# A change to a kernel

A Trainium2 kernel in Tile for eight cores. Each change is traced through the code before it is run; then its result is given, and at the end why.

## The inputs

From the reference program:

~~~python
D_MODEL = 1024
BATCH = 1
SEQ = 512
DEPTH = 2
N_EVEN = (DEPTH + 1) // 2
N_ODD = DEPTH // 2
GRID_W = 64
MLA_HEADS = 8
MLA_Q_LORA = 256
MLA_KV_LORA = 128
MLA_NOPE = 64
MLA_ROPE = 32
MLA_V = 64
MLA_QBLOCK = 128
ROPE_THETA = 10000.0
NA_HEADS = 8
NA_HEAD_DIM = 64
NA_WIN_H = 8
NA_WIN_W = 16
NA_WIDTH = NA_HEADS * NA_HEAD_DIM
RET_HEADS = 4
RET_QK_DIM = 128
RET_V_DIM = 128
RET_CHUNK = 128
RET_QK_W = RET_HEADS * RET_QK_DIM
RET_V_W = RET_HEADS * RET_V_DIM
HY_WIDTH = 512
HY_EMB_DIM = 33
HY_FILTER_HIDDEN = 64
HY_FAST_DECAY = 0.3
HY_SLOW_DECAY = 1.5
HY_TARGET = 1e-2
D_FF = 2816
SHORT_CONV = 3
EPS = 1e-6
A_IN = MLA_Q_LORA + MLA_KV_LORA + MLA_ROPE + 3 * NA_WIDTH
A_OUT = MLA_HEADS * MLA_V + NA_WIDTH
C_IN = 2 * RET_QK_W + 2 * RET_V_W + 3 * HY_WIDTH
C_OUT = RET_V_W + HY_WIDTH
kernel_name = 'hybrid_mla_natten_retnet_hyena_encoder'
~~~

The reference program's inputs, by name, type and shape, before any split over the cores:

~~~text
x: bfloat16 [1, 512, 1024]
mix_pre_norm: bfloat16 [2, 1024]
mix_post_norm: bfloat16 [2, 1024]
ffn_pre_norm: bfloat16 [2, 1024]
ffn_post_norm: bfloat16 [2, 1024]
ffn_w_gate: bfloat16 [2, 1024, 2816]
ffn_w_up: bfloat16 [2, 1024, 2816]
ffn_conv: bfloat16 [2, 3, 2816]
ffn_w_down: bfloat16 [2, 2816, 1024]
a_w_in: bfloat16 [1, 1024, 1952]
a_q_norm: bfloat16 [1, 256]
a_w_q_up: bfloat16 [1, 256, 768]
a_kv_norm: bfloat16 [1, 128]
a_w_kv_up: bfloat16 [1, 128, 1024]
a_rpb: bfloat16 [1, 8, 15, 31]
a_w_out: bfloat16 [1, 1024, 1024]
c_w_in: bfloat16 [1, 1024, 3584]
c_decay_fwd: bfloat16 [1, 4]
c_decay_bwd: bfloat16 [1, 4]
c_short_conv: bfloat16 [1, 3, 1536]
c_filt_w1: bfloat16 [1, 33, 64]
c_filt_b1: bfloat16 [1, 64]
c_filt_w2: bfloat16 [1, 64, 64]
c_filt_b2: bfloat16 [1, 64]
c_filt_w3: bfloat16 [1, 64, 64]
c_filt_b3: bfloat16 [1, 64]
c_filt_w4: bfloat16 [1, 64, 1024]
c_filt_freq: bfloat16 [1, 64]
c_hy_bias: bfloat16 [1, 512]
c_w_out: bfloat16 [1, 1024, 1024]
~~~

## The kernel

This version passes the check below.

~~~python
import math
import numpy as np
import ml_dtypes
import concourse.bass as bass
from concourse import mybir
BF = mybir.dt.bfloat16
F32 = mybir.dt.float32
AF = mybir.ActivationFunctionType
OP = mybir.AluOpType
AX = mybir.AxisListType
G8 = [list(range(8))]
ALL = ("core_a", "core_b", "hbm")
EPS = 1e-6
NEG = -1e30
NLE = "natural_log_exp_and_others"
def input_shard_spec():
    return {
        "x": (None, ALL, None),
        "ffn_w_gate": (None, None, ALL),
        "ffn_w_up": (None, None, ALL),
        "ffn_conv": (None, None, ALL),
        "ffn_w_down": (None, ALL, None),
        "a_rpb": (None, ALL, None, None),
        "c_hy_bias": (None, ALL),
        "c_decay_fwd": (None, ("core_a", "core_b")),
        "c_decay_bwd": (None, ("core_a", "core_b")),
    }
def _bf(a):
    return np.ascontiguousarray(np.asarray(a, dtype=np.float32).astype(ml_dtypes.bfloat16))
def _rope(length, dim):
    inv = 10000.0 ** (-np.arange(0, dim, 2, dtype=np.float64) / dim)
    ang = np.arange(length, dtype=np.float64)[:, None] * inv[None, :]
    return np.cos(ang).T, np.sin(ang).T
def _tables():
    t = {}
    t["ident"] = _bf(np.eye(128))
    t["jj"] = _bf(np.eye(128)[::-1])
    perm = np.zeros((128, 128))
    for p in range(128):
        perm[(p + 64) % 128, p] = 1.0
    t["perm"] = _bf(perm)
    sel = np.zeros((128, 128))
    for i in range(64):
        for j in range(64):
            if i % 32 == j % 32:
                sel[64 + i, 64 + j] = 1.0
    t["sel"] = _bf(sel)
    c, s = _rope(512, 32)
    tq = np.ones((128, 512))
    tq[64:80], tq[80:96] = c, c
    tq[96:112], tq[112:128] = -s, s
    t["tq"] = np.ascontiguousarray(tq.astype(np.float32))
    t["cmp"] = _bf(np.arange(128)[None, :] - np.arange(128)[:, None])
    c, s = _rope(512, 128)
    t["rcos"] = _bf(np.concatenate([c, c]))
    t["rsin"] = _bf(np.concatenate([s, -s]))
    m = np.full((8, 16, 3, 32), NEG)
    for kind, (c0, kc0) in enumerate(((0, 0), (16, 8), (48, 32))):
        for cr in range(16):
            st = min(max(c0 + 15 - cr - 8, 0), 48) - kc0
            m[:, cr, kind, max(st, 0):st + 16] = 0.0
    t["nmask"] = _bf(m.reshape(128, 3, 32))
    f = np.arange(512)
    ph = 2 * np.pi * np.outer(f + 0.5, f + 0.5) / 1024.0
    t["dc"] = _bf(np.cos(ph).reshape(4, 128, 512).transpose(1, 0, 2))
    t["ds"] = _bf(np.sin(ph).reshape(4, 128, 512).transpose(1, 0, 2))
    th = np.pi * (f + 0.5) / 1024.0
    cs = np.stack([np.cos(th), np.sin(th), -np.sin(th)]) / 512.0
    t["hphase"] = np.ascontiguousarray(cs.reshape(3, 4, 128).transpose(2, 0, 1)).astype(np.float32)
    tt = (np.arange(512, dtype=np.float32) / np.float32(511)).astype(np.float32)
    w = (2.0 * math.pi * np.arange(512, dtype=np.float32) / 512).astype(np.float32)
    fb = np.linspace(1e-4, 15, 16, dtype=np.float32)
    fw = (fb[None, :] * w[:, None]).astype(np.float32)
    z = np.concatenate([tt[:, None], np.cos(fw), -np.sin(fw)], axis=-1).astype(np.float32)
    zh = z.T.astype(ml_dtypes.bfloat16)
    zl = (z.T - zh.astype(np.float32)).astype(ml_dtypes.bfloat16)
    t["zt"] = np.ascontiguousarray(np.stack([zh, zl], axis=1))
    deltas = np.linspace(math.log(1e-2) / 1.5, math.log(1e-2) / 0.3, 512, dtype=np.float32)
    win = np.exp(-tt[:, None] * np.abs(deltas)[None, :]).astype(np.float32)
    wb = win.copy()
    wb[0] = 0.0
    wt = np.zeros((8, 128, 4, 128), np.float32)
    for i in range(8):
        wt[i, :, :, 0:64] = win[:, 64 * i:64 * i + 64].reshape(4, 128, 64).transpose(1, 0, 2)
        wt[i, :, :, 64:128] = wb[:, 64 * i:64 * i + 64].reshape(4, 128, 64).transpose(1, 0, 2)
    t["hwin"] = wt.reshape(8 * 128, 512)
    return t
def kernel(tc, ins, outs):
    nc = tc.nc
    out = outs[0]
    V, S, PE, GP, SY = nc.vector, nc.scalar, nc.tensor, nc.gpsimd, nc.sync
    tabs = {k: nc.inline_tensor(v, name="tb_" + k) for k, v in _tables().items()}
    rpbpad = nc.dram_tensor("rpbpad", [15, 64], BF)
    with tc.sbuf_pool(name="sb", bufs=1) as sb, tc.sbuf_pool(name="wk", bufs=2) as wk, \
            tc.psum_pool(name="ps", bufs=8) as pp, \
            nc.allow_non_contiguous_dma(reason="small vectors"), \
            tc.manual_schedule(engines={mybir.EngineType.Activation, mybir.EngineType.DVE, mybir.EngineType.PE, mybir.EngineType.Pool}):
        def st(shape, dt, name):
            return sb.tile(shape, dt, name=name)
        def wt_(shape, dt, tag, bufs=None):
            return wk.tile(shape, dt, name=tag, tag=tag) if bufs is None else wk.tile(shape, dt, name=tag, tag=tag, bufs=bufs)
        def tf():
            return wk.tile([128, 512], F32, name="tf", tag="tf", bufs=6)
        def tb():
            return wk.tile([128, 512], BF, name="tb", tag="tb", bufs=10)
        def x4(shape, dt=BF):
            return wk.tile(shape, dt, name="x4", tag="x4", bufs=5)
        def ps(shape=(128, 512), dt=F32):
            return pp.tile(list(shape), dt, name="ps", tag="ps")
        def cst(key, shape, dt=BF, eng=None, name=None):
            t = st(shape, dt, "c_" + key)
            src = tabs[key]
            n = len(src.shape)
            (eng or SY).dma_start(out=t[:], in_=src[tuple([slice(None)] * n)])
            return t
        ones = st([128, 128], BF, "ones")
        V.memset(ones[:], 1.0)
        wz = st([128, 512], BF, "wz")
        V.memset(wz[:], 0.0)
        epst = st([128, 1], F32, "epst")
        V.memset(epst[:], EPS)
        S.preload_act_table_set(NLE)
        xr = wt_([64, 1024], BF, "rall", bufs=1)
        SY.dma_start(out=xr[:], in_=ins["x"][0])
        grow = st([16, 128], BF, "grow")
        GP.dma_start(out=grow[:], in_=ins["mix_pre_norm"].rearrange("l (k p) -> (l k) p", p=128))
        ident = cst("ident", [128, 128])
        zt = st([33, 2, 512], BF, "c_zt")
        S.dma_start(out=zt[:], in_=tabs["zt"][:, :, :])
        fw = [st([33, 64], BF, "fw1"), st([64, 64], BF, "fw2"), st([64, 64], BF, "fw3")]
        S.dma_start(out=fw[0][:], in_=ins["c_filt_w1"][0])
        wa = wt_([128, 8, 448], BF, "win", bufs=1)
        awin = ins["a_w_in"][0].rearrange("(k p) n -> p k n", p=128)
        for k in range(0, 8, 4):
            SY.dma_start(out=wa[:, k:k + 4, 0:416], in_=awin[:, k:k + 4, 0:416])
        pid = SY.partition_id()
        wq = wt_([128, 2, 8, 128], BF, "snd1", bufs=1)
        wqr = x4([128, 2, 768])
        SY.dma_start(out=wqr[:], in_=ins["a_w_q_up"][0].rearrange("(k p) n -> p k n", p=128))
        tq = st([128, 64], F32, "tq")
        SY.dma_start(out=tq[:], in_=tabs["tq"][:, bass.ds(pid * 64, 64)])
        sel = cst("sel", [128, 128])
        wkv = wt_([128, 1024], BF, "snd2", bufs=1)
        SY.dma_start(out=wkv[:], in_=ins["a_w_kv_up"][0])
        wna = wt_([128, 8, 192], BF, "snd0", bufs=1)
        for j in range(3):
            SY.dma_start(out=wna[:, :, 64 * j:64 + 64 * j], in_=awin[:, :, bass.ds(pid * 64 + (416 + 512 * j), 64)])
        rz = st([15, 64], BF, "rz")
        GP.memset(rz[:], 0.0)
        GP.dma_start(out=rz[:, 16:47], in_=ins["a_rpb"][0, 0])
        fb = []
        for j in range(3):
            fb.append(st([64, 1], F32, f"fb{j}"))
        GP.dma_start(out=fb[0][:], in_=ins["c_filt_b1"].rearrange("o n -> n o"))
        ffr = st([64, 1], F32, "ffr")
        GP.dma_start(out=ffr[:], in_=ins["c_filt_freq"].rearrange("o n -> n o"))
        nmask = cst("nmask", [128, 3, 32], eng=GP)
        GP.dma_start(out=rpbpad[:, :], in_=rz[:])
        gqk = st([128, 3], F32, "gqk")
        GP.dma_start(out=gqk[:, 0:2], in_=ins["a_q_norm"][0].rearrange("(k p) -> p k", p=128))
        GP.dma_start(out=gqk[:, 2:3], in_=ins["a_kv_norm"][0].rearrange("(k p) -> p k", p=128))
        jj = st([128, 128], BF, "c_jj")
        GP.dma_start(out=jj[:], in_=tabs["jj"][:, :])
        GP.dma_start(out=fb[1][:], in_=ins["c_filt_b2"].rearrange("o n -> n o"))
        GP.dma_start(out=fb[2][:], in_=ins["c_filt_b3"].rearrange("o n -> n o"))
        growb = st([48, 128], BF, "growb")
        vm = st([128, 4, 64], BF, "vm")
        vn = st([128, 7, 128], BF, "vn")
        GP.memset(vn[:, :, 0:64], 1.0)
        def after(dma, inst):
            tc.add_manual_dep(dma.ins, inst.ins.name, mybir.DependencyInfo(mybir.DependencyClass.Sync, mybir.DependencyReason.DATA), reason="load order")
        wo, wg, wu, wd = [], [], [], []
        def load_wo(name, key, dep):
            w = sb.tile([128, 8, 1024], BF, name=name, tag=name)
            for h in range(2):
                after(SY.dma_start(out=w[h * 64:h * 64 + 64], in_=ins[key][0, h * 512:(h + 1) * 512, :].rearrange("(r p) n -> p r n", p=64)), dep)
            wo.append(w)
        def load_gu(l, dep):
            g = wt_([128, 8, 352], BF, "wg", bufs=1)
            after(SY.dma_start(out=g[:], in_=ins["ffn_w_gate"][l].rearrange("(k p) n -> p k n", p=128)), dep)
            u = wt_([128, 8, 352], BF, "wu", bufs=1)
            after(SY.dma_start(out=u[:], in_=ins["ffn_w_up"][l].rearrange("(k p) n -> p k n", p=128)), dep)
            wg.append(g), wu.append(u)
        def load_d(l, dep):
            d = wt_([128, 3, 1024], BF, "wd", bufs=1)
            after(SY.dma_start(out=d[:, 0:2, :], in_=ins["ffn_w_down"][l, 0:256, :].rearrange("(k p) n -> p k n", p=128)), dep)
            after(SY.dma_start(out=d[0:96, 2, :], in_=ins["ffn_w_down"][l, 256:352, :]), dep)
            wd.append(d)
        def act_table(x):
            i = S.preload_act_table_set(x)
            return i
        def evac(i, o, src):
            if i % 2:
                S.copy(o, src)
            else:
                V.tensor_copy(o, src)
        gT = st([128, 64], F32, "gT")
        def warm(n):
            p = ps()
            for _ in range(n):
                PE.matmul(p[:], lhsT=ones[:], rhs=wz[:], start=True, stop=True)
        def gain(n, l, a=0, b=8):
            o = n * 16 + l * 8
            return gT[:, o + a:o + b].unsqueeze(2).to_broadcast([128, b - a, 64])
        def v3(t):
            return t[:].rearrange("p (k t) -> p k t", k=8)
        def sqt():
            return wt_([128, 512], BF, "sq")
        def rfrom(sq, extra=()):
            pr = ps((128, 64))
            for k in range(8):
                PE.matmul(pr[:], lhsT=ones[:], rhs=sq[:, k * 64:(k + 1) * 64], start=k == 0, stop=k == 7)
            for x in extra:
                x()
            r = wt_([128, 64], F32, "rstd")
            S.activation(r[:], pr[:], AF.Ln, bias=epst[:], scale=1.0 / 1024)
            S.activation(r[:], r[:], AF.Exp, scale=-0.5)
            return r
        def bc4(r):
            return r[:].unsqueeze(1).to_broadcast([128, 4, 64])
        HALF = [(slice(0, 4), slice(0, 256)), (slice(4, 8), slice(256, 512))]
        def gather(xg, r, mid):
            h = wt_([128, 512], BF, "hown")
            hall = [wt_([128, 8, 256], BF, f"hall{i}", bufs=1) for i in range(2)]
            with tc.collective(replica_groups=G8, shared_outs=[t[:] for t in hall], sems=2) as cc:
                incs = []
                for i, (ks, cs) in enumerate(HALF):
                    hinst[0] = V.tensor_tensor(v3(h)[:, ks], v3(xg)[:, ks], bc4(r), OP.mult)
                    incs.append(cc.remote_dma_broadcast_einops(hall[i][:], h[:, cs], remote_sem=cc.sems[i], repeat="R p f -> S p R f"))
                mid()
                for i in range(2):
                    cc.wait_inc(cc.sems[i], incs[i], acquire=[hall[i][:]])
            return hall
        hinst = [None]
        gT2 = st([128, 24], F32, "gT2")
        nxt = {(1, 0): 0, (3, 0): 1, (1, 1): 2}
        def part(m, sq, mg, n, l, a, b):
            S.activation(sq[:, a * 64:b * 64], m, AF.Square)
            m3 = m.rearrange("p (k t) -> p k t", t=64)
            if mg[1] is not None:
                o = nxt[(n, l)] * 8
                V.tensor_tensor(v3(mg[1])[:, a:b], m3, gT2[:, o + a:o + b].unsqueeze(2).to_broadcast([128, b - a, 64]), OP.mult)
            V.tensor_tensor(v3(mg[0])[:, a:b], m3, gain(n, l, a, b), OP.mult)
        def xgain(E, xT, n, l):
            xg = wt_([128, 512], F32, "xg", bufs=1)
            E.tensor_tensor(v3(xg), v3(xT), gain(n, l), OP.mult)
            return xg
        def renorm(sq, mgs, xT, xg, gnext, mid=None):
            mg, mgg = mgs
            r = rfrom(sq)
            if mid:
                mid()
            xn = wt_([128, 512], F32, "xres")
            sq2 = sqt()
            h = wt_([128, 512], BF, "hown")
            hall = [wt_([128, 8, 256], BF, f"hall{i}", bufs=1) for i in range(2)]
            rall = wt_([128, 8, 64], F32, "rall", bufs=1)
            with tc.collective(replica_groups=G8, shared_outs=[t[:] for t in hall + [rall]], sems=3) as cc:
                incs = []
                for ks, cs in HALF:
                    V.tensor_tensor(v3(mgg)[:, ks], v3(mgg)[:, ks], bc4(r), OP.mult)
                for i, (ks, cs) in enumerate(HALF):
                    V.tensor_tensor(h[:, cs], mgg[:, cs], xg[:, cs], OP.add)
                    incs.append(cc.remote_dma_broadcast_einops(hall[i][:], h[:, cs], remote_sem=cc.sems[i], repeat="R p f -> S p R f"))
                for ks, cs in HALF:
                    V.tensor_tensor(v3(mg)[:, ks], v3(mg)[:, ks], bc4(r), OP.mult)
                for ks, cs in HALF:
                    V.tensor_tensor(xn[:, cs], mg[:, cs], xT[:, cs], OP.add)
                    S.activation(sq2[:, cs], xn[:, cs], AF.Square)
                r2 = rfrom(sq2)
                cc.wait_inc(cc.sems[0], incs[0], acquire=[hall[0][:]])
                incs.append(cc.remote_dma_broadcast_einops(rall[:], r2[:], remote_sem=cc.sems[2], repeat="R p f -> S p R f"))
                for i, t in enumerate([hall[1], rall]):
                    cc.wait_inc(cc.sems[i + 1], incs[i + 1], acquire=[t[:]])
            xgn = xgain(GP, xn, *gnext) if gnext else None
            return xn, xgn, hall, rall[:].rearrange("p r t -> p (r t)")
        def a2a(src, name):
            F = src.shape[2]
            d = x4([128, 8, F]) if F > 64 else wt_([128, 8, F], BF, "a2a64")
            with tc.collective(replica_groups=G8, shared_outs=[d[:]], sems=1) as cc:
                (rc,) = cc.sems
                inc = cc.remote_dma_broadcast_einops(d[:], src[:], remote_sem=rc, rearrange="R p S f -> S p R f")
                cc.wait_inc(rc, inc, acquire=[d[:]])
            return d
        def outproj(oT, w, n, l, mid=None):
            oa = a2a(oT, "oa")
            sq, mg = sqt(), (tf(), tf())
            for h in range(2):
                m = ps((128, 256))
                for dd in range(4):
                    dt = 4 * h + dd
                    for r in range(8):
                        i_ = PE.matmul(m[:, dd * 64:(dd + 1) * 64], lhsT=w[:, r, dt * 128:(dt + 1) * 128], rhs=oa[:, r, :], start=r == 0, stop=r == 7)
                part(m[:], sq, mg, n, l, 4 * h, 4 * h + 4)
            return sq, mg
        pfirst = [None]
        def rk(hall, k):
            return hall[k // 4][:].rearrange("p r (k t) -> p r k t", k=4)[:, :, k % 4, :]
        def proj(hall, w, *cols):
            out_ = [ps() for _ in cols]
            for h in range(2):
                for p, (c0, n) in zip(out_, cols):
                    for k in range(4 * h, 4 * h + 4):
                        i = PE.matmul(p[0:n, :], lhsT=w[:, k, c0:c0 + n], rhs=rk(hall, k), start=k == 0, stop=k == 7)
                        if k == 4:
                            pfirst[0] = i
            return out_ if len(cols) > 1 else out_[0]
        CT = [(0, 128), (128, 128), (256, 96)]
        def conv(E, t, gn, cs, l):
            n = CT[t][1]
            g, c = gn[t], cs[t]
            if E is GP:
                for j, (do, di) in ((0, (slice(1, 512), slice(0, 511))), (2, (slice(0, 511), slice(1, 512)))):
                    d = wt_([128, 512], BF, "ctap", bufs=2)
                    S.activation(d[0:n, :], g[0:n, :], AF.Copy, scale=cw[0:n, t, 3 * l + j:3 * l + j + 1])
                    GP.tensor_tensor(c[0:n, do], c[0:n, do], d[0:n, di], OP.add)
                return
            E.scalar_tensor_tensor(c[0:n, 1:512], g[0:n, 0:511], cw[0:n, t, 3 * l:3 * l + 1], c[0:n, 1:512], OP.mult, OP.add)
            E.scalar_tensor_tensor(c[0:n, 0:511], g[0:n, 1:512], cw[0:n, t, 3 * l + 2:3 * l + 3], c[0:n, 0:511], OP.mult, OP.add)
        def ffn(hall, rv_, l, mid=None, mid3=None, mid2=None, loads=None):
            cs, ge, aa = [], [], []
            gs = proj(hall, wg[l], CT[0], CT[1])
            if loads:
                loads(pfirst[0])
            gs.append(proj(hall, wg[l], CT[2]))
            gn = []
            for t, (c0, n) in enumerate(CT):
                g = tb()
                V.tensor_tensor(g[0:n, :], gs[t][0:n, :], rv_[0:n, :], OP.mult)
                c = tf()
                S.activation(c[0:n, :], g[0:n, :], AF.Copy, scale=cw[0:n, t, 3 * l + 1:3 * l + 2])
                gn.append(g), cs.append(c)
                if t == 1 and mid2:
                    mid2()
                if t:
                    conv(V, t - 1, gn, cs, l)
            S.preload_act_table(AF.Gelu_apprx_tanh)
            conv(V, 2, gn, cs, l)
            for t, (c0, n) in enumerate(CT):
                e = wt_([128, 512], BF, "gelu", bufs=3)
                S.activation(e[0:n, :], cs[t][0:n, :], AF.Gelu_apprx_tanh)
                (V if t == 2 else GP).tensor_tensor(e[0:n, :], e[0:n, :], rv_[0:n, :], OP.mult)
                ge.append(e)
            act_table(NLE)
            if mid3:
                mid3()
            for t, (c0, n) in enumerate(CT):
                u = proj(hall, wu[l], (c0, n))
                a = wt_([128, 512], BF, "act", bufs=3)
                V.tensor_tensor(a[0:n, :], ge[t][0:n, :], u[0:n, :], OP.mult)
                aa.append(a)
            if mid:
                mid()
            pieces = ((0, 1, 2), (3, 4, 5), (6,), (7,))
            dst = [x4([128, 8, 64 * len(d)]) if len(d) > 1 else wt_([128, 8, 64], BF, "a2a64") for d in pieces]
            with tc.collective(replica_groups=G8, shared_outs=[d[:] for d in dst], sems=4) as cc:
                incs = []
                for i, dts in enumerate(pieces):
                    snd = wt_([128, 8, 64 * len(dts)], BF, f"snd{i}", bufs=1)
                    pd = [ps() for _ in dts]
                    for ts in ((0, 1), (2,)) if i == 0 else ((0, 1, 2),):
                        for p, dt in zip(pd, dts):
                            for t in ts:
                                n = CT[t][1]
                                PE.matmul(p[:], lhsT=wd[l][0:n, t, dt * 128:(dt + 1) * 128], rhs=aa[t][0:n, :], start=t == 0, stop=t == 2)
                    for dd, p in enumerate(pd):
                        evac(dd if i < 2 else i, snd[:, :, dd * 64:(dd + 1) * 64], p[:].rearrange("p (s t) -> p s t", s=8))
                    incs.append(cc.remote_dma_broadcast_einops(dst[i][:], snd[:], remote_sem=cc.sems[i], rearrange="R p S f -> S p R f"))
                for i in range(4):
                    cc.wait_inc(cc.sems[i], incs[i], acquire=[dst[i][:]])
            return dst
        def fsum(dst, l):
            sq, mg = sqt(), (tf(), None if l else tf())
            c = 0
            for d in dst:
                w = d.shape[2]
                f = ps((128, w))
                for r in range(8):
                    PE.matmul(f[:], lhsT=ident[:], rhs=d[:, r, :], start=r == 0, stop=r == 7)
                part(f[:], sq, mg, 3, l, c // 64, (c + w) // 64)
                c += w
            return sq, mg
        warm(5)
        px = ps((128, 8, 64), BF)
        for k in range(8):
            PE.transpose(px[:, k, :], xr[:, k * 128:(k + 1) * 128], ident[0:64, 0:64])
        pxf = px[:].rearrange("p k t -> p (k t)")
        fa = [None]
        hcur = [None]
        def farg(j, lazy=False):
            p = ps((64, 512))
            for n in range(2):
                PE.matmul(p[:], lhsT=fw[j][:], rhs=zt[:, n, :] if j == 0 else hcur[0][n][:], start=n == 0, stop=n == 1)
            a = wt_([64, 512], F32, "fa", bufs=1)
            kk = wt_([64, 512], F32, "fk", bufs=1)
            first = lambda: V.tensor_scalar(a[:], p[:], fb[j][:, 0:1], ffr[:, 0:1], OP.add, OP.mult)
            if not lazy:
                first()
            fa[0] = a
            def rest(E, i0=0, i1=4):
                ops = [lambda: E.tensor_scalar(kk[:], a[:], 1.0 / (2 * math.pi), 12582912.0, OP.mult, OP.add),
                       lambda: E.tensor_scalar(kk[:], kk[:], 12582912.0, -2 * math.pi, OP.subtract, OP.mult),
                       lambda: E.tensor_tensor(a[:], a[:], kk[:], OP.add),
                       lambda: E.tensor_scalar(a[:], a[:], 3.1415925, -3.1415925, OP.min, OP.max)]
                if lazy and i0 == 0:
                    first()
                for o in ops[i0:i1]:
                    o()
            return rest
        def fsin(j, split=False):
            a = fa[0]
            hi = tb()[0:64, :]
            hcur[0] = [hi]
            if j == 2:
                S.activation(hi[:], a[:], AF.Sin)
                return
            full = wt_([64, 512], F32, "fk", bufs=1)
            S.activation(full[:], a[:], AF.Sin)
            lo = tb()[0:64, :]
            hcur[0].append(lo)
            def hilo():
                V.tensor_copy(hi[:], full[:])
                V.tensor_tensor(lo[:], full[:], hi[:], OP.subtract)
            if split:
                return hilo
            hilo()
        warm(1)
        x0 = wt_([128, 512], F32, "xres")
        pg = ps((128, 16), BF)
        PE.transpose(pg[:], grow[:], ident[0:16, 0:16])
        frest = farg(0, True)
        sq0 = sqt()
        S.activation(sq0[:], pxf, AF.Square)
        r0 = rfrom(sq0, [lambda: S.copy(x0[:], pxf)])
        warm(2)
        V.tensor_copy(gT[:, 0:16], pg[:])
        xg0 = tf()
        V.tensor_tensor(v3(xg0), px[:], gain(0, 0), OP.mult)
        xsp = st([128, 8, 2, 64], BF, "xsp")
        V.tensor_copy(xsp[:, :, 0, :], v3(xg0))
        V.tensor_tensor(xsp[:, :, 1, :], v3(xg0), xsp[:, :, 0, :], OP.subtract)
        ttr = st([128, 8, 48], BF, "ttr")
        ttm = st([128, 3, 2, 8, 16], BF, "ttm")
        def ttr_load(E, r):
            E.dma_start(out=ttr[r * 16:r * 16 + 16], in_=bass.AP(rpbpad, 64 * r, [[1, 16], [64, 8], [1, 48]]))
        def na_tables():
            for r in range(1, 8, 2):
                ttr_load(GP, r)
        for r in range(0, 8, 2):
            ttr_load(SY, r)
        GP.tensor_copy(wq[:, :, :, 0:96], wqr[:].rearrange("p k (h n) -> p k h n", h=8))
        hall = gather(xg0, r0, na_tables)
        S.copy(wa[:, :, 416:432], wa[:, :, 400:416])
        S.copy(wa[:, :, 432:448], wa[:, :, 384:400])
        S.copy(wq[:, :, :, 96:112], wqr[:].rearrange("p k (h n) -> p k h n", h=8)[:, :, :, 80:96])
        S.copy(wq[:, :, :, 112:128], wqr[:].rearrange("p k (h n) -> p k h n", h=8)[:, :, :, 64:80])
        oq = wt_([128, 2, 128], BF, "dmid", bufs=1)
        V.memset(oq[:, 0, :], 1.0 / 256)
        V.memset(oq[:, 1, :], 1.0 / 128)
        pay = x4([128, 8, 5, 64])
        hinst[0] = V.memset(pay[0:64, :, 4, :], 0.0)
        for j in range(1, 3):
            SY.dma_start(out=fw[j][:], in_=ins[f"c_filt_w{j+1}"][0])
        frest(V, 0, 2)
        pcl = ps((128, 4, 64))
        for kh, js in ((0, (0, 1, 2)), (4, (0, 1)), (0, (3,)), (4, (3,)), (4, (2,))):
            for e in range(2):
                for j in js:
                    lo, n = (64, 64) if j == 3 else (0, 128)
                    for k in range(kh, kh + 4):
                        PE.matmul(pcl[lo:128, j], lhsT=wa[:, k, 128 * j:128 * j + n], rhs=xsp[:, k, e, :], start=k + e + j == 0, stop=k + e == 8 and j == 2)
        pqk, pnv = ps(), ps()
        def nproj(h, w):
            p, c0, n = ((pqk, 0, 128), (pnv, 128, 64))[w]
            for k in range(4 * h, 4 * h + 4):
                PE.matmul(p[0:n, :], lhsT=wna[:, k, c0:c0 + n], rhs=rk(hall, k), start=k == 0, stop=k == 7)
        cl = st([128, 4, 64], F32, "cl")
        for lo, j0, j1 in ((0, 0, 3), (64, 3, 4)):
            V.tensor_tensor(cl[lo:128, j0:j1], pcl[lo:128, j0:j1], r0[lo:128, :].unsqueeze(1).to_broadcast([128 - lo, j1 - j0, 64]), OP.mult)
        clq = st([128, 3, 64], BF, "clq")
        S.activation(clq[:], cl[:, 0:3], AF.Square)
        prq = ps((128, 3, 64))
        for o in range(2):
            for k in range(2):
                PE.matmul(prq[:, o, :], lhsT=oq[:, 0, :], rhs=clq[:, k, :], start=k == 0, stop=k == 1)
        PE.matmul(prq[:, 2, :], lhsT=oq[:, 1, :], rhs=clq[:, 2, :], start=True, stop=True)
        warm(3)
        rqk = st([128, 3, 64], F32, "rqk")
        S.activation(rqk[:], prq[:], AF.Ln, bias=epst[:])
        S.activation(rqk[:], rqk[:], AF.Exp, scale=-0.5)
        krf = st([128, 64], F32, "krf")
        krs = st([128, 2, 64], BF, "krs")
        V.tensor_tensor(krf[64:128], cl[64:128, 3, :], tq[64:128, :], OP.mult)
        V.tensor_copy(krs[64:128, 0], krf[64:128])
        V.tensor_tensor(krs[64:128, 1], krf[64:128], krs[64:128, 0], OP.subtract)
        pkr = ps((128, 64))
        for e in range(2):
            PE.matmul(pkr[:], lhsT=sel[64:128, :], rhs=krs[64:128, e, :], start=e == 0, stop=e == 1)
        clg = st([128, 3, 64], F32, "clg")
        V.tensor_tensor(clg[:], cl[:, 0:3], gqk[:].unsqueeze(2).to_broadcast([128, 3, 64]), OP.mult)
        cn = st([128, 3, 64], F32, "cn")
        V.tensor_tensor(cn[:], clg[:], rqk[:], OP.mult)
        cs_ = st([128, 2, 3, 64], BF, "cs")
        V.tensor_copy(cs_[:, 0], cn[:])
        V.tensor_tensor(cs_[:, 1], cn[:], cs_[:, 0], OP.subtract)
        krp = st([128, 2, 64], BF, "krp")
        V.tensor_copy(krp[64:128, 0], pkr[64:128, :])
        V.tensor_tensor(krp[64:128, 1], pkr[64:128, :], krp[64:128, 0], OP.subtract)
        for e in range(2):
            S.copy(pay[64:128, :, 2 + e, :], krp[64:128, e, :].unsqueeze(1).to_broadcast([64, 8, 64]))
        warm(2)
        pq = [ps((128, 4, 64)) for _ in range(2)]
        for h in range(8):
            n = 0
            for e in range(2):
                for k in range(2):
                    PE.matmul(pq[h // 4][:, h % 4, :], lhsT=wq[:, k, h, :], rhs=cs_[:, e, k, :], start=n == 0, stop=n == 3)
                    n += 1
        pkv = ps((128, 8, 64))
        for h in range(8):
            for e in range(2):
                PE.matmul(pkv[:, h, :], lhsT=wkv[:, 128 * h:128 * h + 128], rhs=cs_[:, e, 2, :], start=e == 0, stop=e == 1)
        sc = 96.0 ** -0.5
        qf = tf()
        qf3 = qf[:].rearrange("p (h t) -> p h t", h=8)
        for g in range(2):
            hs = slice(4 * g, 4 * g + 4)
            V.scalar_tensor_tensor(qf3[:, hs], pq[g][:], sc, tq[:].unsqueeze(1).to_broadcast([128, 4, 64]), OP.mult, OP.mult)
            S.copy(pay[:, hs, 0, :], qf3[:, hs])
        S.copy(pay[0:64, :, 2, :], pkv[0:64])
        for g in range(2):
            hs = slice(4 * g, 4 * g + 4)
            V.tensor_tensor(pay[:, hs, 1, :], qf3[:, hs], pay[:, hs, 0, :], OP.subtract)
        S.copy(pay[64:128, :, 4, :], pkv[64:128])
        gate0 = V.tensor_tensor(pay[0:64, :, 3, :], pkv[0:64], pay[0:64, :, 2, :], OP.subtract)
        frest(V, 2, 4)
        for h in range(2):
            nproj(h, 0)
            nproj(h, 1)
        qkv = x4([128, 8, 5, 64])
        dec = st([128, 2], F32, "dec")
        with tc.collective(replica_groups=G8, shared_outs=[qkv[:]], sems=1) as cc:
            (rc,) = cc.sems
            inc = cc.remote_dma_broadcast_einops(qkv[:].rearrange("p r c t -> p r (c t)"), pay[:].rearrange("p r c t -> p r (c t)"), remote_sem=rc, rearrange="R p S f -> S p R f")
            for kind in range(3):
                j0 = 16 - 8 * kind
                GP.tensor_tensor(ttm[:, kind], ttr[:, :, j0:j0 + 32].rearrange("p a (h b) -> p h a b", h=2),
                                 nmask[:, kind, :].rearrange("p (h b) -> p h b", h=2).unsqueeze(2).to_broadcast([128, 2, 8, 16]), OP.add)
            GP.dma_start(out=dec[:, 0:1], in_=ins["c_decay_fwd"][:, :].to_broadcast([128, 1]))
            cc.wait_inc(rc, inc, acquire=[qkv[:]])
        act_table("silu_and_others")
        hilo = fsin(0, True)
        nk = tb()
        V.tensor_copy(nk[0:64, :], pqk[64:128, :])
        nq = tb()
        gate3 = S.mul(nq[0:64, :].rearrange("p (b r c) -> p b r c", b=4, r=8), pqk[0:64, :].rearrange("p (r b c) -> p b r c", r=8, b=4), 0.125)
        nk3 = nk[0:64, :].rearrange("p (r c) -> p r c", r=8)
        nv = st([64, 7, 8, 16], BF, "nv")
        pn3 = pnv[0:64, :].rearrange("p (r c) -> p r c", r=8)
        ql = wt_([128, 4, 2, 128], BF, "dmid", bufs=1)
        S.copy(nv[:, 0:7:2], pn3.rearrange("p r (w c) -> p w r c", c=16))
        for t in range(4):
            o, src = ql[:, t].rearrange("p a (r t) -> p a r t", r=2), qkv[:, 2 * t:2 * t + 2, 0:2, :].rearrange("p r a t -> p a r t")
            if t == 1:
                S.copy(o, src)
            else:
                (V if t == 0 else GP).tensor_copy(o, src)
        hilo()
        act_table(NLE)
        GP.dma_start(out=dec[:, 1:2], in_=ins["c_decay_bwd"][:, :].to_broadcast([128, 1]))
        cmp_ = st([128, 128], BF, "c_cmp")
        GP.dma_start(out=cmp_[:], in_=tabs["cmp"][:, :])
        for n, k in enumerate(["mix_post_norm", "ffn_pre_norm", "ffn_post_norm"]):
            GP.dma_start(out=growb[n * 16:(n + 1) * 16, :], in_=ins[k].rearrange("l (k p) -> (l k) p", p=128))
        oT = st([128, 8, 64], BF, "oT0")
        oTf = oT[:].rearrange("p s t -> p (s t)")
        mx = st([128, 4], F32, "mx")
        pen = x4([128, 4, 256])
        def nscore(i):
            p = ps((128, 2, 256))
            for b in (2 * i, 2 * i + 1):
                kc0, kind = (0, 8, 24, 32)[b], (0, 1, 1, 2)[b]
                PE.matmul(p[:, b % 2, :], lhsT=nq[0:64, b * 128:(b + 1) * 128], rhs=nk3[:, :, kc0:kc0 + 32].rearrange("p a (h b) -> p h a b", h=2), start=True, stop=False)
                PE.matmul(p[:, b % 2, :], lhsT=jj[:], rhs=ttm[:, kind].rearrange("p h a b -> p (h a b)"), start=False, stop=True)
            V.tensor_reduce(mx[:, 2 * i:2 * i + 2], p[:], AX.X, OP.max, negate=True)
            for b in (2 * i, 2 * i + 1):
                S.activation(pen[:, b, :], p[:, b % 2, :], AF.Exp, bias=mx[:, b:b + 1])
        def finish(po, lo, ov, iv, cs=slice(0, 512)):
            rc = tf()
            hi = 64 - lo
            S.activation(rc[lo:lo + 64, cs], po[hi:hi + 64, cs], AF.Ln)
            S.activation(rc[lo:lo + 64, cs], rc[lo:lo + 64, cs], AF.Exp, scale=-1.0)
            V.tensor_tensor(ov, iv(po[lo:lo + 64, :]), iv(rc[lo:lo + 64, :]), OP.mult)
        kh, kl = qkv[:, :, 2, :], qkv[:, :, 3, :]
        e = x4([128, 4, 512])
        en = x4([128, 8, 128])
        pes = []
        def mscore(t):
            p = ps()
            for n, (a_, b_) in enumerate(((0, kh), (1, kh), (0, kl))):
                PE.matmul(p[:], lhsT=ql[:, t, a_, :], rhs=b_, start=n == 0, stop=n == 2)
            m1 = wt_([128, 4], F32, "m1", bufs=4)
            i = V.tensor_reduce(m1[:, 1:2], p[:], AX.X, OP.max, negate=True)
            pe_ = tb()
            S.activation(pe_[:], p[:], AF.Exp, bias=m1[:, 1:2], accum_out=m1[:, 2:3])
            pes.append((pe_, m1))
            return i
        def mnorm(t):
            pe_, m1 = pes[t]
            V.reciprocal(m1[:, 3:4], m1[:, 2:3])
            V.tensor_scalar(pe_[:], pe_[:], m1[:, 3:4], None, OP.mult)
        def mtrans(t):
            pt = ps((128, 4, 128), BF)
            for u in range(4):
                PE.transpose(pt[:, u, :], pes[t][0][:, u * 128:(u + 1) * 128], ident[:])
            V.tensor_copy(e[:, :, t * 128:(t + 1) * 128], pt[:])
        warm(1)
        nscore(0)
        mscore(0)
        frest = farg(1)
        frest(GP, 0, 3)
        S.copy(nv[:, 1:6:2], pn3[:, :, 8:56].rearrange("p r (w c) -> p w r c", c=16))
        nscore(1)
        mscore(1)
        gate1 = mscore(2)
        mscore(3)
        ptn = [ps((128, 4, 128), BF) for _ in range(2)]
        for b in range(4):
            for h in range(2):
                PE.transpose(ptn[b // 2][:, 2 * (b % 2) + h, :], pen[:, b, h * 128:(h + 1) * 128], ident[:])
        pv = ps((128, 7, 64), BF)
        for w in range(7):
            PE.transpose(pv[:, w, :], nv[:, w].rearrange("p a b -> p (a b)"), ident[0:64, 0:64])
        pvm = ps((128, 4, 64), BF)
        for r in range(8):
            lo = 64 * (r % 2)
            PE.transpose(pvm[lo:lo + 64, r // 2, :], qkv[64:128, r, 4, :], ident[64:128, 64:128])
        mnorm(0)
        V.tensor_copy(en[:, 0:4, :], ptn[0][:])
        S.copy(en[:, 4:8, :], ptn[1][:])
        S.copy(vn[:, :, 64:128], pv[:])
        S.copy(vm[:], pvm[:])
        mnorm(1)
        warm(1)
        mtrans(0)
        warm(1)
        mnorm(2)
        mtrans(1)
        warm(1)
        pon = ps()
        for b in range(4):
            w0 = (0, 1, 3, 4)[b]
            for h in range(2):
                PE.matmul(pon[:, b * 128:(b + 1) * 128], lhsT=vn[:, w0 + 2 * h, :], rhs=en[:, 2 * b + h, :], start=h == 0, stop=h == 1)
        mnorm(3)
        pom = [ps((64, 384)), ps((64, 128))]
        def mpv(t):
            for u in range(4):
                PE.matmul(pom[t // 3][:, t % 3 * 128:t % 3 * 128 + 128], lhsT=vm[:, u, :], rhs=e[:, u, t * 128:(t + 1) * 128], start=u == 0, stop=u == 3)
        mtrans(2)
        mpv(0)
        mpv(1)
        mtrans(3)
        mpv(2)
        mpv(3)
        finish(pon, 64, oT[64:128].rearrange("p r (b c) -> p b r c", b=4), lambda a: a.rearrange("p (b r c) -> p b r c", b=4, r=8))
        S.copy(oTf[0:64, 0:384], pom[0][:])
        gate2 = S.copy(oTf[0:64, 384:512], pom[1][:])
        act_table("silu_and_others")
        cwr = st([6, 352], BF, "cwr")
        SY.dma_start(out=cwr[:], in_=ins["ffn_conv"].rearrange("l j n -> (l j) n"))
        load_wo("wo0", "a_w_out", gate3)
        load_gu(0, gate2)
        hyb = st([128, 1], F32, "hyb")
        GP.dma_start(out=hyb[64:128, :], in_=ins["c_hy_bias"].rearrange("o n -> n o"))
        wc = dc = ds_ = chw = hph = rcos = rsin = perm = None
        def gcst(key, shape, dt, dep):
            t = st(shape, dt, "c_" + key)
            after(SY.dma_start(out=t[:], in_=tabs[key][tuple([slice(None)] * len(tabs[key].shape))]), dep)
            return t
        w4 = st([64, 128], BF, "w4")
        for j in range(2):
            after(SY.dma_start(out=w4[:, j * 64:(j + 1) * 64], in_=ins["c_filt_w4"][0][:, bass.ds(pid * 64 + 512 * j, 64)]), gate1)
        hwin = st([128, 4, 128], F32, "hwin")
        after(SY.dma_start(out=hwin[:].rearrange("p a b -> p (a b)"), in_=tabs["hwin"][bass.ds(pid * 128, 128), :]), gate1)
        def late_loads(gF):
            nonlocal wc, dc, ds_, chw, hph, rcos, rsin, perm
            load_d(0, gF)
            wc = wt_([128, 8, 640], BF, "win", bufs=1)
            cwin = ins["c_w_in"][0].rearrange("(k p) n -> p k n", p=128)
            hd = pid // 2
            hl = pid - hd * 2
            offs = [(0, hd * 128, 128), (128, hd * 128 + 512, 128),
                    (256, pid * 64 + 1024, 64), (320, pid * 64 + 1088 - hl * 128, 64),
                    (384, pid * 64 + 1536, 64), (448, pid * 64 + 2048, 64),
                    (512, pid * 64 + 2560, 64), (576, pid * 64 + 3072, 64)]
            for o, src, n in offs:
                after(SY.dma_start(out=wc[:, :, o:o + n], in_=cwin[:, :, bass.ds(src, n)]), gF)
            dc = gcst("dc", [128, 4, 512], BF, gF)
            ds_ = gcst("ds", [128, 4, 512], BF, gF)
            chw = st([3, 256], BF, "chw")
            V.memset(chw[:], 0.0)
            for j in range(3):
                after(SY.dma_start(out=chw[:, 64 + 64 * j:128 + 64 * j], in_=ins["c_short_conv"][0][:, bass.ds(pid * 64 + 512 * j, 64)]), gF)
            hph = gcst("hphase", [128, 3, 4], F32, gF)
            rcos = gcst("rcos", [128, 512], BF, gF)
            rsin = gcst("rsin", [128, 512], BF, gF)
            perm = gcst("perm", [128, 128], BF, gF)
        pgb = ps((128, 48), BF)
        PE.transpose(pgb[:], growb[:], ident[0:48, 0:48])
        V.tensor_copy(gT[:, 16:64], pgb[:])
        for i, (a_, b_) in enumerate(((16, 32), (48, 8), (24, 40))):
            V.tensor_tensor(gT2[:, 8 * i:8 * i + 8], gT[:, a_:a_ + 8], gT[:, b_:b_ + 8], OP.mult)
        xg = xgain(V, x0, 2, 0)
        frest(V, 3, 4)
        fsin(1)
        act_table(NLE)
        warm(4)
        frest = []
        sq, mg = outproj(oT, wo[0], 1, 0)
        x1, xg, hall, rv_ = renorm(sq, mg, x0, xg, (0, 1), lambda: (frest.append(farg(2, True)), warm(11)))
        lg = st([128, 2], F32, "lg")
        ab = st([128, 2], F32, "lgab")
        V.tensor_scalar(ab[:], dec[:], -1.0, None, OP.mult)
        V.tensor_tensor(ab[:], ab[:], dec[:], OP.min)
        S.activation(ab[:], ab[:], AF.Exp)
        S.activation(ab[:], ab[:], AF.Ln, bias=1.0)
        frest[0](V)
        act_table("silu_and_others")
        fsin(2)
        V.tensor_scalar(lg[:], dec[:], 0.0, None, OP.min)
        V.tensor_tensor(lg[:], lg[:], ab[:], OP.subtract)
        lsc = st([128, 1], F32, "lsc")
        V.memset(lsc[:], -0.5 * math.log(128.0))
        bia = st([128, 3, 2], F32, "bia")
        for n in range(3):
            V.tensor_scalar(bia[:, n], lg[:], 128.0 * (n + 1), -0.5 * math.log(128.0), OP.mult, OP.add)
        nlg = st([128, 1], F32, "nlg")
        V.tensor_scalar(nlg[:], lg[:, 1:2], -1.0, None, OP.mult)
        pcw = ps((128, 3, 6), BF)
        for t, (c0, n) in enumerate(CT):
            PE.transpose(pcw[0:n, t, :], cwr[:, c0:c0 + n], ident[0:6, 0:6])
        cw = st([128, 3, 6], F32, "cw")
        V.tensor_copy(cw[:, 0:2, :], pcw[:, 0:2, :])
        V.tensor_copy(cw[0:96, 2, :], pcw[0:96, 2, :])
        hab = st([128, 4, 128], BF, "hab")
        def filt4():
            pf = ps((128, 4, 128))
            for t in range(4):
                PE.matmul(pf[:, t, :], lhsT=hcur[0][0][:, t * 128:(t + 1) * 128], rhs=w4[:], start=True, stop=True)
            hfb = tf()[:].rearrange("p (a b) -> p a b", a=4)
            V.tensor_tensor(hfb[:], pf[:], hwin[:], OP.mult)
            GP.tensor_tensor(hab[:, :, 0:64], hfb[:, :, 0:64], hfb[:, :, 64:128], OP.add)
            GP.tensor_tensor(hab[:, :, 64:128], hfb[:, :, 64:128], hfb[:, :, 0:64], OP.subtract)
        dm = st([128, 896], BF, "dm")
        def decay():
            dmid = wt_([128, 2, 128], F32, "dmid", bufs=1)
            V.tensor_scalar(dmid[:, 0], cmp_[:], 0.0, lg[:, 0:1], OP.max, OP.mult)
            V.tensor_scalar(dmid[:, 1], cmp_[:], 0.0, nlg[:, 0:1], OP.min, OP.mult)
            V.tensor_tensor(dmid[:, 0], dmid[:, 0], dmid[:, 1], OP.add)
            for b in range(7):
                o = dm[:, b * 128:(b + 1) * 128]
                if b == 3:
                    S.activation(o, dmid[:, 0], AF.Exp, bias=lsc[:])
                elif b < 3:
                    S.activation(o, cmp_[:], AF.Exp, scale=nlg[:, 0:1], bias=bia[:, 2 - b, 1:2])
                else:
                    S.activation(o, cmp_[:], AF.Exp, scale=lg[:, 0:1], bias=bia[:, b - 4, 0:1])
        dst = ffn(hall, rv_, 0, mid=filt4, mid3=decay,
                  loads=late_loads)
        pC, pS = ps((128, 4, 128)), ps((128, 4, 128))
        def spectrum(tab, p):
            for ft in range(4):
                for t in range(4):
                    PE.matmul(p[:, ft, :], lhsT=tab[:, t, ft * 128:(ft + 1) * 128], rhs=hab[:, t, :], start=t == 0, stop=t == 3)
        sq, mg = fsum(dst, 0)
        x2, xg, hall, rv_ = renorm(sq, mg, x1, xg, (2, 1), lambda: (spectrum(dc, pC), spectrum(ds_, pS), warm(7)))
        act_table("silu_and_others")
        def hb(i):
            return hph[:, i, :].unsqueeze(2).to_broadcast([128, 4, 64])
        K = st([128, 2, 4, 64], F32, "hK")
        tmp = wt_([128, 4, 64], F32, "ty", bufs=4)
        V.tensor_tensor(K[:, 0], pC[:, :, 0:64], hb(0), OP.mult)
        V.tensor_tensor(tmp[:], pS[:, :, 0:64], hb(1), OP.mult)
        GP.tensor_tensor(K[:, 0], K[:, 0], tmp[:], OP.add)
        tmp2 = wt_([128, 4, 64], F32, "ty", bufs=4)
        V.tensor_tensor(K[:, 1], pC[:, :, 64:128], hb(2), OP.mult)
        V.tensor_tensor(tmp2[:], pS[:, :, 64:128], hb(0), OP.mult)
        GP.tensor_tensor(K[:, 1], K[:, 1], tmp2[:], OP.add)
        def conv3(p, j, lo, c=None):
            if c is None:
                c = conv3a(p, j, lo)
            V.scalar_tensor_tensor(c[lo:128, 1:512], p[lo:128, 0:511], hcw[lo:128, j, 0:1], c[lo:128, 1:512], OP.mult, OP.add)
            V.scalar_tensor_tensor(c[lo:128, 0:511], p[lo:128, 1:512], hcw[lo:128, j, 2:3], c[lo:128, 0:511], OP.mult, OP.add)
            return c
        def conv3a(p, j, lo):
            c = tf()
            S.activation(c[lo:128, :], p[lo:128, :], AF.Copy, scale=hcw[lo:128, j, 1:2])
            return c
        pch = ps((128, 2, 4), BF)
        for j in range(2):
            PE.transpose(pch[:, j, 0:3], chw[:, j * 128:(j + 1) * 128], ident[0:3, 0:3])
        hcw = st([128, 2, 4], F32, "hcw")
        V.tensor_copy(hcw[:, :, 0:3], pch[:, :, 0:3])
        rcr, rsr = tb(), tb()
        V.tensor_tensor(rcr[:], rcos[:], rv_, OP.mult)
        V.tensor_tensor(rsr[:], rsin[:], rv_, OP.mult)
        pgx, pxv = proj(hall, wc, (384, 128), (512, 128))
        xvn, gxn = tb(), tb()
        V.tensor_tensor(xvn[:], pxv[:], rv_, OP.mult)
        zxv = conv3(xvn, 1, 0)
        V.tensor_tensor(gxn[:], pgx[:], rv_, OP.mult)
        u = tb()
        V.tensor_tensor(u[64:128, :], zxv[64:128, :], zxv[0:64, :], OP.mult)
        raws, qk, tt_ = [], [], []
        for j in range(2):
            p = proj(hall, wc, (128 * j, 128))
            if j == 0:
                load_wo("wo1", "c_w_out", pfirst[0])
                load_gu(1, pfirst[0])
                load_d(1, pfirst[0])
            raw = wt_([128, 512], BF, "rraw")
            S.copy(raw[:], p[:])
            t1 = wt_([128, 512], BF, "rt1")
            V.tensor_tensor(t1[:], raw[:], rcr[:], OP.mult)
            t2 = wt_([128, 512], BF, "rt2")
            V.tensor_tensor(t2[:], raw[:], rsr[:], OP.mult)
            tt_.append((t1, t2))
        pvt = proj(hall, wc, (256, 128))
        pu = ps((128, 4, 64), BF)
        for t in range(4):
            PE.transpose(pu[:, t, :], u[64:128, t * 128:(t + 1) * 128], ident[64:128, 64:128])
        un = wt_([128, 4, 64], BF, "hun", bufs=1)
        V.tensor_copy(un[:], pu[:])
        for t1, t2 in tt_:
            p2 = ps()
            PE.matmul(p2[:], lhsT=ident[:], rhs=t1[:], start=True, stop=False)
            PE.matmul(p2[:], lhsT=perm[:], rhs=t2[:], start=False, stop=True)
            r = tb()
            S.copy(r[:], p2[:])
            qk.append(r)
        rvt = tb()
        V.tensor_tensor(rvt[:], pvt[:], rv_, OP.mult)
        pU = ps((128, 2, 4, 64))
        for j, tab in enumerate((dc, ds_)):
            for ft in range(4):
                for t in range(4):
                    PE.matmul(pU[:, j, ft, :], lhsT=tab[:, t, ft * 128:(ft + 1) * 128], rhs=un[:, t, :], start=t == 0, stop=t == 3)
        sp, rs_ = [], []
        for t in range(4):
            p = ps()
            PE.matmul(p[:], lhsT=qk[1][:, t * 128:(t + 1) * 128], rhs=qk[0][:], start=True, stop=True)
            sp.append(p)
        pv = ps((128, 4, 128), BF)
        for t in range(4):
            PE.transpose(pv[:, t, :], rvt[:, t * 128:(t + 1) * 128], ident[:])
        s3 = tb()
        S.copy(s3[:], sp[3][:])
        rv = st([128, 4, 128], BF, "rv")
        S.copy(rv[:], pv[:])
        zx0 = conv3a(gxn, 0, 64)
        gate = tf()
        S.activation(gate[0:64, :], gxn[0:64, :], AF.Silu)
        act_table(NLE)
        Y = st([128, 2, 4, 64], BF, "hY")
        ys = [wt_([128, 4, 64], F32, "ty", bufs=4) for _ in range(4)]
        for n, (a_, b_) in enumerate(((0, 0), (1, 1), (1, 0), (0, 1))):
            V.tensor_tensor(ys[n][:], pU[:, a_], K[:, b_], OP.mult)
        GP.tensor_tensor(Y[:, 0], ys[0][:], ys[1][:], OP.add)
        for t in range(4):
            s_ = wt_([128, 512], BF, "gelu" if t < 3 else "act", bufs=3)
            if t == 3:
                GP.tensor_tensor(s_[:], s3[:], dm[:, 0:512], OP.mult)
            else:
                V.tensor_tensor(s_[:], sp[t][:], dm[:, 384 - 128 * t:896 - 128 * t], OP.mult)
            rs_.append(s_)
            if t == 0:
                GP.tensor_tensor(Y[:, 1], ys[2][:], ys[3][:], OP.subtract)
        py = ps()
        def inverse(j, tab, fts):
            for ft in fts:
                PE.matmul(py[64:128, :], lhsT=Y[:, j, ft, :], rhs=tab[:, ft, :], start=j + ft == 0, stop=j == 1 and ft == 3)
        conv3(gxn, 0, 64, zx0)
        inverse(0, dc, range(4))
        inverse(1, ds_, range(2))
        po = ps()
        for t in range(4):
            PE.matmul(po[:], lhsT=rv[:, t, :], rhs=rs_[t][:], start=t == 0, stop=t == 3)
        osq = tb()
        S.activation(osq[:], po[:], AF.Square)
        inverse(1, ds_, range(2, 4))
        pr = ps()
        PE.matmul(pr[:], lhsT=ones[:], rhs=osq[:], start=True, stop=True)
        oT = st([128, 8, 64], BF, "oT1")
        oTf = oT[:].rearrange("p s t -> p (s t)")
        og = tf()
        V.tensor_tensor(og[0:64, :], po[0:64, :], gate[0:64, :], OP.mult)
        yb = tf()
        V.scalar_tensor_tensor(yb[64:128, :], u[64:128, :], hyb[64:128, 0:1], py[64:128, :], OP.mult, OP.add)
        V.tensor_tensor(oTf[64:128, :], yb[64:128, :], zx0[64:128, :], OP.mult)
        rr = tf()
        S.activation(rr[0:64, :], pr[0:64, :], AF.Ln, bias=epst[0:64, :], scale=1.0 / 128)
        S.activation(rr[0:64, :], rr[0:64, :], AF.Exp, scale=-0.5)
        V.tensor_tensor(oTf[0:64, :], og[0:64, :], rr[0:64, :], OP.mult)
        warm(12)
        sq, mg = outproj(oT, wo[1], 1, 1)
        x3, xg, hall, rv_ = renorm(sq, mg, x2, xg, None, lambda: warm(12))
        dst = ffn(hall, rv_, 1)
        sq, (mg, _) = fsum(dst, 1)
        r = rfrom(sq)
        xb = st([128, 8, 64], BF, "xb")
        xo2 = wt_([64, 1024], BF, "rall", bufs=1)
        xall = sb.tile([64, 2, 8, 512], BF, name="xall", tag="wo0")
        with tc.collective(replica_groups=G8, shared_outs=[xall[:, 0], xall[:, 1]], sems=2) as cc:
            incs = []
            for h, (ks, cs) in enumerate(HALF):
                V.tensor_tensor(v3(mg)[:, ks], v3(mg)[:, ks], bc4(r), OP.mult)
                V.tensor_tensor(xb[:, ks], v3(mg)[:, ks], v3(x3)[:, ks], OP.add)
                pf = ps((64, 4, 128), BF)
                for k in range(4):
                    PE.transpose(pf[:, k, :], xb[:, 4 * h + k, :], ident[:])
                xo = xo2[:, h * 512:(h + 1) * 512]
                S.copy(xo[:], pf[:].rearrange("p k t -> p (k t)"))
                incs.append(cc.remote_dma_broadcast_einops(xall[:, h], xo[:], remote_sem=cc.sems[h], repeat="R p f -> S p R f"))
            for h in range(2):
                cc.wait_inc(cc.sems[h], incs[h], acquire=[xall[:, h]])
        for h in range(2):
            SY.dma_start(out=out[0].rearrange("(r t) d -> t r d", r=8)[:, :, h * 512:(h + 1) * 512], in_=xall[:, h])
~~~

## The check

Each version is built for the chip and then run in the instruction-level simulator with its race detector on. The run must end, and the outputs must be finite and agree with the reference within bounds. A version can fail by a data race, a semaphore race, a deadlock, NaN or inf, wrong values, a read of memory that it has not written, or a refusal by the build. The simulator fills memory that was never written with NaN and refuses most reads of bytes that still belong to an earlier tile. Tile gives a tile its slot at its first write; tiles of one tag take their slots in the order in which the code first writes them, while other ready work may be reordered; a deadlock over slots is found when the kernel is built. The race detector takes semaphore waits and drains, with what follows from them, as order. Queue order serves between TensorE's matmuls and transposes, except in the row-tile case below; on another engine it does not order a compute instruction's write after an earlier compute instruction's read, whatever the distance. It also counts as data races, when nothing orders them, two engines on one PSUM bank and 32-partition quadrant, reads included; two matmuls from different row tiles of one tiling mode into one bank and quadrant; and two Pool instructions in which different Q7 cores both read or both write the same 16 partitions, the cores being counted from each operand's start partition. A wait on an engine's compute instruction covers its earlier compute instructions. Most reads of SBUF or PSUM bytes last written under another tensor's name are refused, padding included.

## Change 1, to the kernel above

~~~diff
--- before.py
+++ after.py
@@ -3,6 +3,7 @@
 import ml_dtypes
 import concourse.bass as bass
 from concourse import mybir
+from concourse.libnrt import PhysicalAddress, get_dma_mask_from_physical, logical_to_physical_core_id
 BF = mybir.dt.bfloat16
 F32 = mybir.dt.float32
 AF = mybir.ActivationFunctionType
@@ -912,17 +913,23 @@
         xo2 = wt_([64, 1024], BF, "rall", bufs=1)
         xall = sb.tile([64, 2, 8, 512], BF, name="xall", tag="wo0")
         with tc.collective(replica_groups=G8, shared_outs=[xall[:, 0], xall[:, 1]], sems=2) as cc:
-            incs = []
             for h, (ks, cs) in enumerate(HALF):
                 V.tensor_tensor(v3(mg)[:, ks], v3(mg)[:, ks], bc4(r), OP.mult)
                 V.tensor_tensor(xb[:, ks], v3(mg)[:, ks], v3(x3)[:, ks], OP.add)
                 pf = ps((64, 4, 128), BF)
                 for k in range(4):
                     PE.transpose(pf[:, k, :], xb[:, 4 * h + k, :], ident[:])
-                xo = xo2[:, h * 512:(h + 1) * 512]
-                S.copy(xo[:], pf[:].rearrange("p k t -> p (k t)"))
-                incs.append(cc.remote_dma_broadcast_einops(xall[:, h], xo[:], remote_sem=cc.sems[h], repeat="R p f -> S p R f"))
-            for h in range(2):
-                cc.wait_inc(cc.sems[h], incs[h], acquire=[xall[:, h]])
+                S.copy(xo2[:, h * 512:(h + 1) * 512], pf[:].rearrange("p k t -> p (k t)"))
+            for arm in tc.SwitchCoreId([mybir.EngineType.Pool], n=128):
+                me = arm.logical % 8
+                chip = arm.logical - me
+                phys = [logical_to_physical_core_id(chip + q) for q in range(8)]
+                dst = PhysicalAddress.from_phys(phys[0])
+                masks = [get_dma_mask_from_physical(p, phys[0]) for p in phys]
+                for h in range(2):
+                    cc.remote_dma(xall[:, h, me, :], xo2[:, h * 512:(h + 1) * 512], remote_sem=cc.sems[h], pid=dst.pnc, routing_id=dst.rid, dma_engine_mask=masks[me])
+                if me == 0:
+                    for h in range(2):
+                        cc.wait_inc(cc.sems[h], sum(bin(m).count("1") for m in masks), acquire=[xall[:, h]])
         for h in range(2):
             SY.dma_start(out=out[0].rearrange("(r t) d -> t r d", r=8)[:, :, h * 512:(h + 1) * 512], in_=xall[:, h])
~~~

### Trace

1. The diff, hunk by hunk.
 - Import hunk: three names, `PhysicalAddress`, `get_dma_mask_from_physical` and `logical_to_physical_core_id`. No buffer is touched.
 - `incs = []` goes, with both `incs.append(cc.remote_dma_broadcast_einops(xall[:, h], ...))` and the unconditional `cc.wait_inc(cc.sems[h], incs[h], acquire=[xall[:, h]])`. This touches `xall` (tag "wo0"), `cc.sems[0]` and `cc.sems[1]`.
 - The alias `xo` goes. `S.copy` now writes `xo2[:, h * 512:(h + 1) * 512]` directly (tag "rall").
 - A `tc.SwitchCoreId` on Pool with n=128 is added. Each arm issues two `cc.remote_dma` into `xall[:, h, me, :]`. Only the arms with `me == 0` hold `cc.wait_inc`.
 - The two output DMAs on SY are not changed. They still read `xall[:, h]`.

2. The copies. For h=0 `S.copy` reads `pf`, a [64, 4, 128] bf16 tile viewed as [64, 512], and writes `xo2` columns 0..511. For h=1 it writes columns 512..1023. These are the same bytes as through `xo`. Dropping the name alters nothing: `xo` was a view of `xo2`, so the writer's tensor name is still that of `xo2`. ScalarE may read PSUM bf16 at an element-aligned address, and it writes SBUF here. Closed by the slice itself.

3. The source order. The first broadcast used to be issued between the halves, and now both sends come after both copies. Do the sends read `xo2` before the copies finish? Both are traced accesses of one tile, `S.copy` writing and `cc.remote_dma` reading, and Tile draws the read-after-write edge across engines. `pf` takes a fresh slot of the 8 "ps" slots for each h, and the release of each follows its copy. Nothing new closes a cycle there.

4. Shapes of a send. `xall` is [64, 2, 8, 512], so `xall[:, h, me, :]` is [64, 512]. The source `xo2[:, h*512:(h+1)*512]` is also [64, 512]. For logical 0: me=0, chip=0. For logical 3: me=3, chip=0, slot 3 is written. For logical 127: me=7, chip=120, slot 7. All indices lie inside 8. Partitions 0..63 are written on both sides. Legal.

5. The destination. `dst = PhysicalAddress.from_phys(phys[0])`, where `phys[0]` is the physical id of logical core `chip + 0`. So all eight cores of a chip, core 0 among them, write into one core's SBUF: the core with me=0. After the sends, that core's `xall[:, h]` holds rows r=0..7 of half h, sixteen [64, 512] blocks over both halves. No send names any other core. This differs from the removed call, whose pattern `repeat="R p f -> S p R f"` placed a copy on every receiver.

6. The semaphore count on core 0. The wait is `sum(bin(m).count("1") for m in masks)`, one unit per engine bit over the eight senders, for each half. Sender q uses `masks[q]`, since `dma_engine_mask=masks[me]`, so the sum covers exactly the engines that are named. Half 0 goes to `cc.sems[0]` and half 1 to `cc.sems[1]`, so the two halves cannot fill each other's count. The Trainium skill, in "DMA: Bandwidth & Descriptors", says that each participating engine posts a +1 after its data and that only the full count means that all has landed. Whether `remote_dma` with a mask increments exactly once per bit is not printed, so a hang or an early pass from this place remains possible but unsupported.

7. Is the slot on core 0 free when peers write it? `xall` has tag "wo0", shared with `load_wo("wo0", ...)`, and bufs is 1. The reads of `wo[0]` are the matmuls in `outproj(oT, wo[0], 1, 0)`, far earlier. `shared_outs=[xall[:, 0], xall[:, 1]]` is kept, so the collective still declares the outputs; the ready signalling is inside the builder and not shown. No finding.

8. What of cores with me=1..7? Core 3 runs its arm: two sends into core 0's `xall[:, h, 3, :]`, then `if me == 0` is false in Python, so no wait is emitted. The switch ends. The next code is outside every arm:
 `for h in range(2): SY.dma_start(out=out[0]..., in_=xall[:, h])`.
 It is issued on all eight cores. On core 3 it reads partitions 0..63 of core 3's own `xall`.

9. Who writes those bytes on core 3 before that read? Candidates: a memset of `xall`, of which there is none; a local write, of which there is none, as the only mentions of `xall` are the tile call, `shared_outs`, the send, the acquire and the output DMA; a peer's send, which step 5 shows always goes to `phys[0]`. So core 3 never receives anything under the name `xall`.

10. What do the bytes hold there? `xall` takes 2·8·512·2 = 16384 bytes per partition. The tile "wo0" is [128, 8, 1024] bf16, also 8·1024·2 = 16384 bytes, in the same slot under the same tag. `load_wo("wo0", "a_w_out", gate3)` filled partitions 0..127 on every core with two DMAs. So on cores 1..7 the output DMA reads the layer-0 output projection weights, last written under the tensor name wo0. The check refuses most reads of bytes last written under another tensor's name. The first h=0 read already meets this, and no timing can alter it, because no writer exists.

11. Could the shared_outs declaration count as a write for the simulator? It lets Tile see a producer at build time, so the build need not object, but it moves no data; on these cores no increment and no data arrive. Were the read let through, each of these cores would put weights into its `out`, a value fault after the refusal.

12. Other places, briefly. The output read on core 0 follows the Pool waits through `acquire`, so it is ordered there. Core 1 may reach its read before core 0 finishes, but the two touch different SBUF, so that is no race. `bin(m)` and the mask lookups are plain Python. `dst` rebinds the earlier list, which `fsum(dst, 1)` has already consumed; that closes it.

13. Weighing. The certain fault on every schedule is the unconditional read of `xall` on cores 1 to 7, whose bytes still belong to the wo0 tile. The mask count and the builder's handling of a wait in one arm are only possible faults. The forecast is a refused read of stale bytes at the output DMA.

Verdict before the run: it reads memory that it has not written, or goes out of bounds (chance of passing: 10 in 100).

### Result

The version read memory that it had not written, or went out of bounds.

~~~text
concourse.bass_interp.WorkerFailure: Worker process crashed during simulation: 3 (exit code 1), 4 (exit code 1), 6 (exit code 1), 8 (exit code 1)
Worker 3 raised RuntimeError: Attempt to read data for sbuf tensor xall_1779 (id: 243) accessed memory that's potentially conflicting with
- wo0_645 (line 175, id: 87)
(The other workers' errors are in this exception's `raised`, and on stderr.)
~~~

## Trying a fix

Steps 8 to 10 found it: on worker 3, as on 4, 6 and 8, the closing SY DMA reads xall_1779 (id 243), whose bytes still belong to wo0_645 (id 87). The read has to go where the blocks arrive, into the `me == 0` arms.

~~~diff
--- before.py
+++ after.py
@@ -932,4 +932,4 @@
                     for h in range(2):
                         cc.wait_inc(cc.sems[h], sum(bin(m).count("1") for m in masks), acquire=[xall[:, h]])
-        for h in range(2):
-            SY.dma_start(out=out[0].rearrange("(r t) d -> t r d", r=8)[:, :, h * 512:(h + 1) * 512], in_=xall[:, h])
+                    for h in range(2):
+                        GP.dma_start(out=out[0].rearrange("(r t) d -> t r d", r=8)[:, :, h * 512:(h + 1) * 512], in_=xall[:, h])
~~~

Only the core that receives all eight blocks now reads `xall`, and the read in the arm waits for that arm's count. The DMA is on Pool because the switch covers Pool alone. Seven cores leave `out` unwritten: if the check compares every core's output, this ends in NaN. The bit count per mask, which the first fault hid, is also untested, so the odds are about even. Chance of passing: 50 in 100.

The patched version passed the check.

The run confirms that reading `xall` only in the `me == 0` arms cures the fault, in the simulator, not on a chip. The try says "as on 4, 6 and 8"; the message prints the read only for worker 3, so for the others it is likely. The patch keeps the gather to one core and gives up the write of `out` on the other seven; any user of those outputs would have to be mended.

## Why change 1 failed

The rule comes from the check's text: most reads of bytes last written under another tensor's name are refused, and the message shows that this one is. Before the change the removed broadcast protected the output read, since `repeat="R p f -> S p R f"` pushed every block to every core. The announced wait could not: the join pads the other arms' counts, so the read proceeds there without data. Whether anybody uses the other cores' `out` is not printed.

The trace in hindsight. Steps 5, 8, 9 and 10 decided it, and they hold.

Step 11, "on these cores no increment and no data arrive": no data arrives, but the join pads the count, which lets the read proceed. Step 12, "follows the Pool waits through `acquire`": by default `cc.wait_inc` executes nothing on Pool; the later read of `xall` itself waits for the count.

Step 6's doubt about increments per mask bit is settled for the simulator, as the patched version passes with the same sum. Step 4's "Partitions 0..63 are written on both sides" is loose: a send only reads `xo2` and writes `xall`; its verdict on the shapes stands. Step 7 left the ready signalling to lines not shown. Step 11's value fault was not run. The patched version leaves `out` unwritten on those cores and passes, so the check does not fail for their missing outputs, and that it would have failed for wrong ones is unsupported.

To carry over. When a broadcast to all cores becomes sends to one core, check on every other core who writes the destination tile before each read that stays outside the arms, above all when the tile takes over another tensor's slot.
